# A change to a kernel

A Trainium2 kernel in Tile for eight cores. Each change is traced through the code before it is run; then its result is given, and at the end why.

## The inputs

From the reference program:

~~~python
D_MODEL = 1024
BATCH = 1
SEQ = 256
DEPTH = 2
CTX_LEN = 256
GRID_W = 64
NORM_EPS = 1e-6
N_BRANCHES = 3
GLA_HEADS = 4
GLA_DK = D_MODEL // (2 * GLA_HEADS)
GLA_DV = D_MODEL // GLA_HEADS
GLA_QK = GLA_HEADS * GLA_DK
GLA_V = GLA_HEADS * GLA_DV
GLA_RANK = 16
GLA_TEMP = 16.0
GLA_CHUNK = 64
HEAD_DIM = 128
ATT_Q_HEADS = D_MODEL // HEAD_DIM
ATT_KV_HEADS = ATT_Q_HEADS // 4
ATT_GROUP = ATT_Q_HEADS // ATT_KV_HEADS
ATT_Q = ATT_Q_HEADS * HEAD_DIM
ATT_KV = ATT_KV_HEADS * HEAD_DIM
ROPE_THETA = 10000.0
Q_BLOCK = 128
LRU_WIDTH = D_MODEL
LRU_BLOCKS = 8
LRU_BW = LRU_WIDTH // LRU_BLOCKS
LRU_C = 8.0
LRU_CONV = 4
LRU_CONV_LEFT = 2
D_FF = 2816
FFN_CONV = 3
FFN_CONV_LEFT = 1
IN_SPLITS = (GLA_QK, GLA_QK, GLA_V, GLA_V, GLA_RANK, GLA_RANK,
             ATT_Q, ATT_KV, ATT_KV, LRU_WIDTH, LRU_WIDTH, N_BRANCHES * D_MODEL)
D_IN = 2 * GLA_QK + 2 * GLA_V + 2 * GLA_RANK + ATT_Q + 2 * ATT_KV + 2 * LRU_WIDTH + N_BRANCHES * D_MODEL
~~~

The reference program's inputs, by name, type and shape, before any split over the cores:

~~~text
x: bfloat16 [1, 256, 1024]
c: bfloat16 [1, 1024]
ctx: bfloat16 [1, 256, 1024]
c_ctx: bfloat16 [1024]
w_ada: bfloat16 [2, 1024, 6144]
b_ada: bfloat16 [2, 6144]
norm_gains: bfloat16 [2, 4, 1024]
w_in: bfloat16 [2, 1024, 9760]
gla_w_decay: bfloat16 [2, 2, 16, 512]
gla_b_decay: bfloat16 [2, 2, 512]
gla_norm_g: bfloat16 [2, 1024]
att_q_norm_g: bfloat16 [2, 128]
att_k_norm_g: bfloat16 [2, 128]
lru_conv_w: bfloat16 [2, 4, 1024]
lru_conv_b: bfloat16 [2, 1024]
lru_w_gates: bfloat16 [2, 2, 2, 8, 128, 128]
lru_b_gates: bfloat16 [2, 2, 2, 1024]
lru_lambda: bfloat16 [2, 2, 1024]
w_branch: bfloat16 [2, 3, 1024, 1024]
w_out: bfloat16 [2, 1024, 1024]
ffn_w_up: bfloat16 [2, 1024, 5632]
ffn_conv_w: bfloat16 [2, 3, 5632]
ffn_conv_b: bfloat16 [2, 5632]
ffn_w_down: bfloat16 [2, 2816, 1024]
~~~

## The kernel

This version passes the check below. Parts that the changes do not touch are left out, as marked.

~~~python
import math
import ml_dtypes
import numpy as np
import concourse.bass as bass
from concourse import mybir
BF = mybir.dt.bfloat16
F32 = mybir.dt.float32
U8 = mybir.dt.uint8
ALU = mybir.AluOpType
AF = mybir.ActivationFunctionType
ET = mybir.EngineType
AX = mybir.AxisListType
ALL = ("core_a", "core_b", "hbm")
G8 = [list(range(8))]
D = 1024
EPS = 1e-6
MTS = (128, 128, 96)
NF, NB = 13, 16
# ... lines 19 to 36 left out
    ident = np.eye(128, dtype=np.float32).astype(bf)
    d = np.arange(128)
    axis, half, j = d // 64, (d % 64) // 32, d % 32
# ... lines 40 to 43 left out
    rope = np.concatenate([np.cos(ang), np.sin(ang)], axis=1).astype(bf)
    rot = np.zeros((128, 128), np.float32)
# ... lines 46 to 55 left out
    hs = ((p[:, None] // 32 == p[None, :] // 32) & (p[:, None] % 16 == p[None, :] % 16)).astype(np.float32)
    return hs, ident, rope, rot.astype(bf), np.concatenate([mf, mb], axis=1)
def kernel(tc, ins, outs):
    nc = tc.nc
    V, S, P, PE, SP = nc.vector, nc.scalar, nc.gpsimd, nc.tensor, nc.sync
# ... lines 61 to 69 left out
    with es:
        cst = es.enter_context(tc.sbuf_pool(name="cst", bufs=1))
        wp = es.enter_context(tc.sbuf_pool(name="wp", bufs=1))
        ap_ = es.enter_context(tc.sbuf_pool(name="act", bufs=1))
        tmp = es.enter_context(tc.sbuf_pool(name="tmp", bufs=1))
        sm = es.enter_context(tc.sbuf_pool(name="sm", bufs=3))
        ps = es.enter_context(tc.psum_pool(name="ps", bufs=8))
        def ft(name):
            return tmp.tile([128, 512], F32, name=name, tag="F", bufs=NF)
        def bt(name):
            return tmp.tile([128, 512], BF, name=name, tag="B", bufs=NB)
        def bank(dt=F32, shape=None, name="pst"):
            return ps.tile(shape or [128, 512], dt, name=name, tag="bank")
        xin = bt("xin")
        prow = cst.tile([92, 128], BF, name="prow")
        ident = cst.tile([128, 128], BF, name="ident")
        pida = S.partition_id()
        for t_ in range(2):
            for h_ in range(2):
                for q_, n_, p_, src in ((SP, 0, pid, "x"), (S, 64, pida, "ctx")):
                    xo = q_.snap(128 * t_ + 16 * p_)
# ... lines 91 to 113 stand in the diff
            "aq": 3104 + 128 * pid, "ak": 4128 + 128 * (pid // 4), "ly": 5664 + 128 * pid, "r": 2048 + 128 * pid,
            "g0": 6688 + 128 * pid, "g1": 7712 + 128 * pid, "g2": 8736 + 128 * pid,
        }
        win, wbr, wout, wup, wdn = {}, {}, {}, {}, {}
        snapped = {}
        def load_seg(l, n_, hold=None):
            w_ = {"lr": 32, "vv": 384}.get(n_, 128)
            t = wp.tile([128, 8, w_], BF, name="w_" + n_)
            win[l, n_] = t
            hold_(t[0:1, 0, 0:1], hold)
            for j, m_ in enumerate(("v0", "v1", "av") if n_ == "vv" else (n_,)):
                if m_ not in snapped:
                    snapped[m_] = offs[m_] if isinstance(offs[m_], int) else SP.snap(offs[m_])
                cw = min(w_, 128)
                SP.dma_start(
                    out=t[:, :, 128 * j:128 * j + cw],
                    in_=ins["w_in"][l, :, bass.ds(snapped[m_], cw)].rearrange("(k p) c -> p k c", p=128),
                )
        def load_br(l, hold=None):
# ... lines 133 to 138 left out
            t = wp.tile([128, D], BF, name="wout")
# ... lines 140 to 142 left out
        def load_up(l, hold=None):
            t = wp.tile([128, 8, 2, 352], BF, name="wup")
            wup[l] = t
            hold_(t[0:1, 0, 0, 0:1], hold)
            for gv in range(2):
                SP.dma_start(
                    out=t[:, :, gv, :],
                    in_=ins["ffn_w_up"][l, :, bass.ds(up_off + 2816 * gv, 352)].rearrange("(k p) c -> p k c", p=128),
                )
        def load_dn(l):
            t = wp.tile([128, 3, D], BF, name="wdn")
# ... lines 154 to 162 stand in the diff
            (10, 18, ins["lru_b_gates"].rearrange("l d g p -> (l d g) p")),
            (18, 22, ins["lru_lambda"].rearrange("l d p -> (l d) p")),
            (22, 26, ins["gla_b_decay"].rearrange("l d p -> (l d) p")),
            (8, 10, ins["lru_conv_b"][:, :]),
            (26, 28, ins["gla_norm_g"][:, :]),
# ... lines 168 to 178 stand in the diff
        V.memset(zeros[:], 0.0)
        atf = cst.tile([128, 512], BF, name="atf")
        atb = cst.tile([128, 512], BF, name="atb")
        V.memset(atf[:], 0.0)
# ... lines 183 to 191 stand in the diff
        V.memset(epsc[:, 2:3], 1e-18)
        V.memset(epsc[:, 3:4], -math.log(4.0))
        X = cst.tile([128, 512], F32, name="X")
        def allgather(dst, src, pattern, n=16):
            with tc.collective(replica_groups=G8, shared_outs=[dst], sems=1) as c:
                (r,) = c.sems
                c.remote_dma_broadcast_einops(dst, src, remote_sem=r, repeat=pattern)
                c.wait_inc(r, n, acquire=[dst])
        def alltoall(dst, src, pattern, n=16):
            with tc.collective(replica_groups=G8, shared_outs=[dst], sems=1) as c:
                (r,) = c.sems
                c.remote_dma_broadcast_einops(dst, src, remote_sem=r, rearrange=pattern)
                c.wait_inc(r, n, acquire=[dst])
        tset = lambda n_: S.preload_act_table_set(n_)
        SET_A, SET_B, SET_S, SET_C = "natural_log_exp_and_others", "exp_and_others", "softplus", "silu_and_others"
        def act(out, in_, f, **kw):
            return S.activation(out, in_, f, **kw)
        def row_rstd(ss, n, scale):
            p_ = bank(name="p_hs")
            PE.matmul(p_[0:n, 0:1], hsum[0:n, 0:n], ss, start=True, stop=True)
            u = sm.tile([128, 1], F32, name="rs_u")
            act(u[0:n, :], p_[0:n, 0:1], AF.Ln, scale=scale, bias=epsc[0:n, 0:1])
# ... lines 214 to 222 stand in the diff
            r = row_rstd(ss[0:n, :], n, 1.0 / 1024.0)
            xh = bt("xh")
            V.tensor_scalar(xh[0:n, :], src, r, None, ALU.mult)
            pt = bank(BF, [128, 4, 128], name="psT")
# ... lines 227 to 245 stand in the diff
            for k in range(8):
# ... lines 247 to 261 stand in the diff
        V.tensor_copy(par[:], p_par[:])
        bada = lambda l: par[:, 16 + 6 * l:22 + 6 * l]
        gain = lambda l, g: par[:, 28 + 32 * l + 8 * g:36 + 32 * l + 8 * g]
        ec = sm.tile([128, 16], F32, name="ec")
# ... lines 266 to 273 left out
        def mod_part(l):
            p_ = bank(F32, [128, 6, 2], name="psmod")
            mine = sm.tile([128, 6, 2], F32, name="mm", bufs=1)
            for j in range(6):
                for k in range(8):
                    PE.matmul(p_[:, j, :], wada[l][:, k, 128 * j:128 * j + 128], silc[:, k, :], start=(k == 0), stop=(k == 7))
            V.tensor_tensor(mine[:], p_[:], bada(l).unsqueeze(2).broadcast_to([128, 6, 2]), ALU.add)
            m = cst.tile([128, 8, 12], F32, name="mods", bufs=2)
            return m, mine
        def mod_view(m):
            return m[:].rearrange("p r f -> p (r f)").rearrange("p (v k s) -> p v k s", v=6, k=8)
# ... lines 285 to 288 left out
        def row_vec(m, j, l, g, fac, name):
# ... lines 290 to 293 left out
                V.tensor_copy(be[:, :, j_], bv[:, :, j_ // 2].rearrange("p (h k) -> p k h", h=2).unsqueeze(3).broadcast_to([128, 4, 2, 16]))
            p_ = bank(name="p_bv")
            for k in range(4):
                PE.matmul(p_[:, 128 * k:128 * k + 128], be[:, k].rearrange("p j h a -> p (j h a)"), ident[:], start=True, stop=True)
# ... lines 298 to 316 stand in the diff
                    SP.dma_start(out=wg[:, l], in_=ins["lru_w_gates"][l, :, :, 0].rearrange("d g i j -> i (d g) j"))
        rot = cst.tile([128, 128], BF, name="rot")
        rope = cst.tile([128, 2, 256], BF, name="rope")
        mask = cst.tile([128, 2, 512], U8, name="mask")
        SP.dma_start(out=mask[:], in_=d_mask[:, :].rearrange("p (a b) -> p a b", a=2))
        SP.dma_start(out=rot[:], in_=d_rot[:, :])
        SP.dma_start(out=rope[:], in_=d_rope[:, :].rearrange("p (a b) -> p a b", a=2))
# ... lines 324 to 327 left out
        SP.dma_start(out=frow[0:6], in_=fsl(ins["ffn_conv_w"].rearrange("l t c -> (l t) c")))
        SP.dma_start(out=frow[6:8], in_=fsl(ins["ffn_conv_b"]))
# ... lines 330 to 336 left out
        qn_g = lambda l: lpar[:, 28 + l:29 + l]
# ... lines 338 to 343 left out
        gkn = cst.tile([128, 2], F32, name="gkn")
# ... lines 345 to 351 left out
        V.tensor_scalar(ncoef[:], lsp[:], 4.0, None, ALU.mult)
        cdiag = cst.tile([128, 2, 4, 128], BF, name="cdiag")
        def make_cdiag(l):
            for k in range(4):
# ... lines 356 to 362 stand in the diff
                for m in range(3):
                    w_ = MTS[m]
                    PE.transpose(p_f[0:w_, 3 * gv + m, :], frow[:, gv, 128 * m:128 * m + w_], ident[0:8, 0:8])
# ... lines 366 to 388 stand in the diff
            nt = 512 - t0
            hN = modulated(hin, A1, S1)
            if l == 1:
                load_br(1, hN[0:1, 7, 0:1])
                load_out(1)
                load_up(1)
# ... lines 395 to 412 stand in the diff
                PE.matmul(p_z[:], wdec[:, l, dd, :], lr, start=True, stop=True)
                sp_ = ft("sp%d" % dd)
                act(sp_[:], p_z[:], AF.Softplus, scale=-1.0, bias=nbd[:, l, dd:dd + 1])
                sps.append(sp_)
            tset(SET_B)
            c0t = ft("cumf")
            V.tensor_tensor_scan(c0t[:], sps[0][:], zeros[:], 0.0, ALU.add, ALU.add)
# ... lines 420 to 426 stand in the diff
                PE.matmul(p_xc[:].rearrange("p (s t) -> p s t", s=2), cdiag[:, l, k, :], xpad[:, :, k:k + 256], start=(k == 0), stop=(k == 3))
            xc = bt("xc")
            act(xc[:], p_xc[:], AF.Identity, bias=conv_b(l))
            p_k = proj("k")
            tg = {}
            for dd in range(2):
                for g in range(2):
                    p_g = bank(name="p_gate")
                    PE.matmul(p_g[:], wg[:, l, 2 * dd + g, :], xc[:], start=True, stop=True)
# ... lines 436 to 442 stand in the diff
            db = ft("db")
            mids_f = c0t[:].rearrange("p (n t) -> p n t", n=4)[:, :, 63:64]
            mids_b = c1t[:, 0:512].rearrange("p (n t) -> p n t", n=4)[:, :, 64:65]
            midsub(df, c0t[:], mids_f.broadcast_to([128, 4, 128]))
# ... lines 447 to 464 left out
            qd, ki = [], []
            for dd in range(2):
                k_ = bt("ki%d" % dd)
                V.tensor_tensor(k_[:], p_k[:], E[dd][1][:], ALU.mult)
                q_ = bt("qd%d" % dd)
# ... lines 470 to 476 stand in the diff
            yw = ft("yw")
            V.scalar_tensor_tensor(yw[:, t0:], ysq[:, t0:], 1.0, p_y[:, t0:], ALU.add, ALU.mult)
            p_r = proj("r", need=True)
            rt = ft("rt")
# ... lines 481 to 483 left out
            la, lt = [], []
            for dd in range(2):
# ... lines 486 to 489 left out
                la.append(a)
                lt.append(t)
            yt = ft("yt")
            act(yt[:, t0:], yw[:, t0:], AF.Tanh, scale=0.7978845608028654)
# ... lines 494 to 500 stand in the diff
                V.scalar_tensor_tensor(gx[:], tg[dd, 1][:], 1.0, xc[:], ALU.add, ALU.mult)
                m2s.append(m2)
                gxs.append(gx)
# ... lines 504 to 510 stand in the diff
                act(lm[:], m2s[dd][:], AF.Ln, bias=epsc[:, 2:3])
# ... lines 512 to 525 stand in the diff
                    sl = slice(128 * n, 128 * n + 128)
                    PE.matmul(p_a[:, sl], ki[dd][:, sl], qd[dd][:, sl], start=True, stop=True)
                V.copy_predicated(at[:, t0:], mask[:, dd, t0:], p_a[:, t0:])
            p_kt = bank(BF, [128, 6, 128], name="p_kt")
            order = [(0, 0), (0, 1), (0, 2), (1, 1), (1, 0), (1, 3)]
            for j, (dd, n) in enumerate(order):
# ... lines 532 to 562 stand in the diff
            for st in range(3):
                for dd in range(2):
                    j = 3 * dd + st
                    if dd == 0:
                        p_u = bank(name="p_u")
# ... lines 568 to 572 left out
            for st in range(3):
                for dd in range(2):
# ... lines 575 to 579 left out
                        V.tensor_scalar(tb[:], pus[j], e_, None, ALU.mult)
                    else:
                        w_ = bt("wst")[:, 0:256]
                        V.tensor_tensor(w_, pus[j], prev[dd][:], ALU.add)
# ... lines 584 to 617 stand in the diff
                for n in range(n0, 4):
                    sl = slice(128 * n, 128 * n + 128)
                    parts = [(vt[:, n, vs], atf[:, sl]), (vt[:, n, vs], atb[:, sl])]
                    for dd in range(2):
                        if (dd, n) in T:
# ... lines 623 to 630 stand in the diff
                act(sq[:, t0:], p_ov[hf_][:, t0:], AF.Square)
                PE.matmul(p_s[:, t0:], ones[:], sq[:, t0:], start=(hf_ == 0), stop=(hf_ == 1))
            ln = ft("aln")
# ... lines 634 to 727 stand in the diff
                act(junk[0:nr, :], py, AF.Square, accum_out=ss[0:nr, :])
                t = ft("yb")
# ... lines 730 to 792 stand in the diff
                tset(SET_S)
            else:
                ob = bt("ob")
# ... lines 796 to 799 left out
        for j in range(2):
            for h_ in range(2):
                q_ = 32 * j + 16 * h_
                SP.dma_start(out=ov[j, h_], in_=oall[q_:q_ + 16, :, :])
~~~

## The check

Each version is built for the chip and then run in the instruction-level simulator with its race detector on. The run must end, and the outputs must be finite and agree with the reference within bounds. A version can fail by a data race, a semaphore race, a deadlock, NaN or inf, wrong values, a read of memory that it has not written, or a refusal by the build. The simulator fills memory that was never written with NaN and refuses most reads of bytes that still belong to an earlier tile. Tile gives a tile its slot at its first write; tiles of one tag take their slots in the order in which the code first writes them, while other ready work may be reordered; a deadlock over slots is found when the kernel is built.

## Change 1, to the kernel above

~~~diff
--- before.py
+++ after.py
@@ -91,23 +91,31 @@
                     r_ = n_ + 32 * t_ + 16 * h_
                     q_.dma_start(out=xin[r_:r_ + 16, :], in_=ins[src][0, bass.ds(xo, 16), 512 * h_:512 * h_ + 512])
         P.dma_start(out=ident[:], in_=d_id[:, :])
+        wada = {}
+        wada[0] = wp.tile([128, 8, 768], BF, name="wada")
+        def ada_part(l, h_):
+            return wada[l][:, 4 * h_:4 * h_ + 4, :], ins["w_ada"][l, 512 * h_:512 * h_ + 512, :].rearrange("(k p) c -> p k c", p=128)
+        o_, i_ = ada_part(0, 0)
+        P.dma_start(out=o_, in_=i_)
         P.dma_start(out=prow[0:8, :], in_=ins["c"][0, :].rearrange("(k p) -> k p", p=128))
         P.dma_start(out=prow[8:16, :], in_=ins["c_ctx"][:].rearrange("(k p) -> k p", p=128))
         P.dma_start(out=prow[16:28, :], in_=ins["b_ada"].rearrange("l (i q) -> (l i) q", i=6))
         P.dma_start(out=prow[28:92, :], in_=ins["norm_gains"].rearrange("l g (k p) -> (l g k) p", p=128))
         hsum = cst.tile([128, 128], F32, name="hsum")
         P.dma_start(out=hsum[:], in_=d_hs[:, :])
+        o_, i_ = ada_part(0, 1)
+        P.dma_start(out=o_, in_=i_)
         es.enter_context(tc.manual_schedule(engines={ET.Activation, ET.PE, ET.SP}))
         def hold_(t, hold):
             if hold is not None:
                 V.tensor_copy(t, hold)
-        wada = {}
         def load_ada(l, hold=None):
             t = wp.tile([128, 8, 768], BF, name="wada")
             hold_(t[0:1, 0, 0:1], hold)
+            wada[l] = t
             for h_ in range(2):
-                SP.dma_start(out=t[:, 4 * h_:4 * h_ + 4, :], in_=ins["w_ada"][l, 512 * h_:512 * h_ + 512, :].rearrange("(k p) c -> p k c", p=128))
-            wada[l] = t
+                o_, i_ = ada_part(l, h_)
+                SP.dma_start(out=o_, in_=i_)
         offs = {
             "lr": 3072, "lx": 4640 + 128 * pid, "q": 128 * (pid // 2), "k": 512 + 128 * (pid // 2),
             "v0": 1024 + 128 * pid, "v1": 1024 + 128 * (pid + 1 - 2 * (pid % 2)), "av": 4384 + 128 * (pid // 4),
@@ -154,9 +162,7 @@
             wdn[l] = t
             SP.dma_start(out=t[:, 0:2, :], in_=ins["ffn_w_down"][l, 0:256, :].rearrange("(m p) c -> p m c", p=128))
             SP.dma_start(out=t[0:96, 2, :], in_=ins["ffn_w_down"][l, 256:352, :])
-        load_ada(0)
         load_seg(0, "lr")
-        load_seg(0, "lx")
         lrow = cst.tile([32, 128], BF, name="lrow")
         for r0, r1, src in (
             (0, 8, ins["lru_conv_w"].rearrange("l t p -> (l t) p")),
@@ -168,11 +174,11 @@
             (28, 30, ins["att_q_norm_g"][:, :]),
             (30, 32, ins["att_k_norm_g"][:, :]),
         ):
-            P.dma_start(out=lrow[r0:r1, :], in_=src)
+            SP.dma_start(out=lrow[r0:r1, :], in_=src)
         wdec = cst.tile([32, 2, 2, 128], BF, name="wdec")
         V.memset(wdec[:], 0.0)
         for dd in range(2):
-            S.dma_start(out=wdec[16 * dd:16 * dd + 16, :, dd, :], in_=ins["gla_w_decay"][:, dd].rearrange("l r c -> r l c"))
+            SP.dma_start(out=wdec[16 * dd:16 * dd + 16, :, dd, :], in_=ins["gla_w_decay"][:, dd].rearrange("l r c -> r l c"))
         ones = cst.tile([128, 128], BF, name="ones")
         V.memset(ones[:], 1.0)
         zeros = cst.tile([128, 512], BF, name="zeros")
@@ -183,9 +189,6 @@
         V.memset(atb[:], 0.0)
         xpad = cst.tile([128, 2, 260], BF, name="xpad")
         V.memset(xpad[:], 0.0)
-        upads = [cst.tile([128, 2, 258], BF, name="upad%d" % i) for i in range(4)]
-        for t in upads:
-            V.memset(t[:], 0.0)
         epsc = cst.tile([128, 4], F32, name="epsc")
         V.memset(epsc[:, 0:1], EPS)
         V.memset(epsc[:, 1:2], 128.0 * EPS)
@@ -214,9 +217,18 @@
             r = sm.tile([128, 1], F32, name="rs_r")
             act(r[0:n, :], u[0:n, :], AF.Exp, scale=-0.5)
             return r[0:n, :]
-        def gathered(al, nj):
-            return al[:].rearrange("p r (k j a) -> p r k j a", k=8, a=16), nj
-        def norm_send(src, n, gather=True):
+        def warm(n):
+            p_ = bank(name="p_warm")
+            for _ in range(n):
+                PE.matmul(p_[:], ones[:], zeros[:], start=True, stop=True)
+        def exchange(parts):
+            with tc.collective(replica_groups=G8, shared_outs=[d_ for d_, _ in parts], sems=len(parts)) as c:
+                rs_ = list(c.sems)
+                for r_, (d_, s_) in zip(rs_, parts):
+                    c.remote_dma_broadcast_einops(d_, s_, remote_sem=r_, repeat="R p f -> S p R f")
+                for r_, (d_, s_) in zip(rs_, parts):
+                    c.wait_inc(r_, 16, acquire=[d_])
+        def norm_send(src, n, extra=None, nwarm=8):
             sq = bt("sq")
             ss = sm.tile([128, 1], F32, name="ss")
             act(sq[0:n, :], src, AF.Square, accum_out=ss[0:n, :])
@@ -227,19 +239,15 @@
             for k in range(4):
                 PE.transpose(pt[:, k, 0:n], xh[0:n, 128 * k:128 * k + 128], ident[0:n, 0:n])
             nj = n // 32
-            mine = tmp.tile([128, 8 * 16 * nj], BF, name="hTmine%d" % nj, bufs=1)
-            for h_ in range(2):
-                o = mine[:, 64 * nj * h_:64 * nj * h_ + 64 * nj].rearrange("p (k j a) -> p k j a", k=4, a=16)
-                i_ = pt[:, :, 0:n].rearrange("p k (j h a) -> p h k j a", h=2, a=16)[:, h_]
-                if h_ == 0:
-                    act(o, i_, AF.Copy)
-                else:
-                    V.tensor_copy(o, i_)
-            al = ap_.tile([128, 8, 8 * 16 * nj], BF, name="hTall", tag="hTall")
-            if not gather:
-                return al, mine, nj
-            allgather(al[:], mine[:], "R p f -> S p R f")
-            return gathered(al, nj)
+            mine = tmp.tile([128, 4 * n], BF, name="hTmine%d" % nj, bufs=1)
+            V.tensor_copy(mine[:].rearrange("p (k t) -> p k t", k=4), pt[:, :, 0:n])
+            al = ap_.tile([128, 8, 4 * n], BF, name="hTall", tag="hTall")
+            parts = [(al[:], mine[:])]
+            if extra is not None:
+                parts.append(extra())
+            exchange(parts)
+            warm(nwarm)
+            return al[:].rearrange("p r (k j h a) -> p r k j h a", k=4, h=2, a=16), nj
         def modulated(al_nj, A, Sh):
             al, nj = al_nj
             hN = ap_.tile([128, 8, 128 * nj], BF, name="hN", tag="hN")
@@ -247,15 +255,13 @@
                 for s in range(nj // 2):
                     t_ = 128 * (nj - 2) if s == 0 else 0
                     o = hN[:, k, t_:t_ + 256].rearrange("p (j r a) -> p j r a", j=2, r=8)
-                    i_ = al[:, :, k, 2 * s:2 * s + 2, :].rearrange("p r j a -> p j r a")
+                    i_ = al[:, :, k % 4, 2 * s:2 * s + 2, k // 4, :].rearrange("p r j a -> p j r a")
                     if k in (2, 5):
                         act(o, i_, AF.Identity, scale=A[:, k, s:s + 1], bias=Sh[:, k, s:s + 1])
                     else:
                         V.tensor_scalar(o, i_, A[:, k, s:s + 1], Sh[:, k, s:s + 1], ALU.mult, ALU.add)
             return hN
         tset(SET_A)
-        al0, mine0, nj0 = norm_send(xin[:], 128, gather=False)
-        V.tensor_copy(X[:], xin[:])
         p_par = bank(BF, [128, 92], name="p_par")
         PE.transpose(p_par[:], prow[:], ident[0:92, 0:92])
         par = cst.tile([128, 92], F32, name="par")
@@ -298,19 +304,18 @@
             B = cst.tile([128, 512], BF, name=name)
             act(B[:], p_[:], AF.Copy)
             return B
-        m0t, m0mine = mod_part(0)
-        with tc.collective(replica_groups=G8, shared_outs=[al0[:], m0t[:]], sems=2) as c:
-            r0, r1 = c.sems
-            c.remote_dma_broadcast_einops(al0[:], mine0[:], remote_sem=r0, repeat="R p f -> S p R f")
-            c.remote_dma_broadcast_einops(m0t[:], m0mine[:].rearrange("p a b -> p (a b)"), remote_sem=r1, repeat="R p f -> S p R f")
-            c.wait_inc(r0, 16, acquire=[al0[:]])
-            c.wait_inc(r1, 16, acquire=[m0t[:]])
-        h0 = gathered(al0, nj0)
+        def mods0():
+            mt_["t"], mine = mod_part(0)
+            return mt_["t"][:], mine[:].rearrange("p a b -> p (a b)")
+        mt_ = {}
+        h0 = norm_send(xin[:], 128, mods0, 12)
+        V.tensor_copy(X[:], xin[:])
+        m0t = mt_["t"]
         m0 = mod_view(m0t)
         A1, S1 = scale_vec(m0, 1, 0, 0, "A1_0"), m0[:, 0]
         late = m0t[0:1, 7, 0:1]
-        for n_ in ("q", "k", "ly", "r", "vv", "aq", "ak", "g2", "g1", "g0"):
-            load_seg(0, n_, late if n_ == "q" else None)
+        for n_ in ("lx", "q", "k", "ly", "r", "aq", "ak", "vv", "g2", "g0", "g1"):
+            load_seg(0, n_, late if n_ == "lx" else None)
             if n_ == "q":
                 wg = cst.tile([128, 2, 4, 128], BF, name="wg")
                 for l in range(2):
@@ -356,7 +361,6 @@
                 V.tensor_scalar(cdiag[:, l, k, :], ident[:], lpar[:, 4 * l + k:4 * l + k + 1], None, ALU.mult)
         make_cdiag(0)
         fpar = cst.tile([128, 6, 8], F32, name="fpar")
-        fdiag = {}
         def make_fpar():
             p_f = bank(BF, [128, 6, 8], name="p_f")
             for gv in range(2):
@@ -366,23 +370,15 @@
             for gv in range(2):
                 V.tensor_copy(fpar[:, 3 * gv:3 * gv + 2, :], p_f[:, 3 * gv:3 * gv + 2, :])
                 V.tensor_copy(fpar[0:96, 3 * gv + 2, :], p_f[0:96, 3 * gv + 2, :])
-        def make_fdiag(l):
-            t = cst.tile([128, 18, 128], BF, name="fdiag")
-            for gv in range(2):
-                for tap in range(3):
-                    for m in range(3):
-                        w_ = MTS[m]
-                        V.tensor_scalar(t[0:w_, (gv * 3 + m) * 3 + tap, 0:w_], ident[0:w_, 0:w_],
-                                        fpar[0:w_, 3 * gv + m, 3 * l + tap:3 * l + tap + 1], None, ALU.mult)
-            fdiag[l] = t
         rows = {}
         def mods_rest(l, m):
             rows[l] = (row_vec(m, 2, l, 1, 0.5, "B1_%d" % l), scale_vec(m, 4, l, 2, "A2_%d" % l), m[:, 3], row_vec(m, 5, l, 3, 1.0, "B2_%d" % l))
         hin = h0
-        pend = ["lr", "lx", "q", "k", "ly", "r", "vv", "aq", "ak", "g2", "g1", "g0"]
-        def next_seg(l, hold):
-            if l == 0 and pend:
-                load_seg(1, pend.pop(0), hold)
+        pend = ["lr", "lx", "q", "k", "ly", "r", "aq", "ak", "vv", "g2", "g0", "g1"]
+        def next_segs(l, n, hold):
+            if l == 0:
+                for i in range(n):
+                    load_seg(1, pend.pop(0), hold if i == 0 else None)
         for l in range(2):
             last = l == 1
             t0 = 256 if last else 0
@@ -395,18 +391,18 @@
                 load_dn(1)
             def lhs_tok(k, i):
                 return hN[:, k, 128 * i:128 * i + 128]
-            def proj(name, need=False):
-                w_ = 32 if name == "lr" else 128
-                p_ = bank(name="pj_" + name)
+            def proj(*names, need=False):
                 f0 = t0 if need else 0
-                W = win[l, name]
+                ps_ = [bank(name="pj_" + n_) for n_ in names]
                 for k in range(8):
-                    PE.matmul(p_[0:w_, f0:], W[:, k, :], hN[:, k, f0:], start=(k == 0), stop=(k == 7))
-                return p_
-            p_lr = proj("lr")
+                    for n_, p_ in zip(names, ps_):
+                        w_ = 32 if n_ == "lr" else 128
+                        PE.matmul(p_[0:w_, f0:], win[l, n_][:, k, :], hN[:, k, f0:], start=(k == 0), stop=(k == 7))
+                return ps_ if len(names) > 1 else ps_[0]
+            p_lr, p_lx = proj("lr", "lx")
             lr = bt("lr")[0:32, :]
             V.tensor_copy(lr, p_lr[0:32, :])
-            p_lx = proj("lx")
+            act(xpad[:, :, 2:258], p_lx[:].rearrange("p (s t) -> p s t", s=2), AF.Copy)
             sps = []
             for dd in range(2):
                 p_z = bank(name="pz%d" % dd)
@@ -420,7 +416,6 @@
             c1t = tmp.tile([128, 513], F32, name="cumb", bufs=1)
             V.memset(c1t[:, 0:1], 0.0)
             V.tensor_tensor_scan(c1t[:, 1:513], sps[1][:], zeros[:], 0.0, ALU.add, ALU.add)
-            act(xpad[:, :, 2:258], p_lx[:].rearrange("p (s t) -> p s t", s=2), AF.Copy)
             p_q = proj("q", need=True)
             p_xc = bank(name="p_xc")
             for k in range(4):
@@ -436,7 +431,6 @@
                     t = (ft if g == 0 else bt)("tg%d%d" % (dd, g))
                     act(t[:], p_g[:], AF.Tanh, scale=0.5, bias=hbg[:, l, 2 * dd + g:2 * dd + g + 1])
                     tg[dd, g] = t
-            next_seg(l, tg[1, 1][0:1, 0:1])
             def midsub(dst, src, mids):
                 V.tensor_tensor(dst[:].rearrange("p (n t) -> p n t", n=4), src.rearrange("p (n t) -> p n t", n=4), mids, ALU.subtract)
             df = ft("df")
@@ -470,7 +464,6 @@
                 V.scalar_tensor_tensor(q_[:, t0:], p_q[:, t0:], 128.0 ** -0.5, E[dd][0][:, t0:], ALU.mult, ALU.mult)
                 qd.append(q_)
                 ki.append(k_)
-            next_seg(l, qd[1][0:1, 511:512])
             p_y = proj("ly", need=True)
             ysq = ft("ysq")
             act(ysq[:, t0:], p_y[:, t0:], AF.Square, scale=math.sqrt(0.044715))
@@ -494,7 +487,7 @@
             m2s, gxs = [], []
             for dd in range(2):
                 a2 = ft("a2")
-                act(a2[:], la[dd][:], AF.Square)
+                P.tensor_tensor(a2[:], la[dd][:], la[dd][:], ALU.mult)
                 m2 = ft("m2%d" % dd)
                 V.scalar_tensor_tensor(m2[:], a2[:], 1.0, lt[dd][:], ALU.add, ALU.mult)
                 gx = bt("gx%d" % dd)
@@ -504,7 +497,65 @@
             gy = bt("gy")
             V.scalar_tensor_tensor(gy[:, t0:], yt[:, t0:], 1.0, p_y[:, t0:], ALU.add, ALU.mult)
             tset(SET_A)
-            next_seg(l, gy[0:1, 511:512])
+            vt = tmp.tile([128, 4, 384], BF, name="vt", bufs=1)
+            def v_tile(i):
+                p_v = bank(name="p_v")
+                for k in range(8):
+                    PE.matmul(p_v[:, 0:384], lhs_tok(k, i), win[l, "vv"][:, k, :], start=(k == 0), stop=(k == 7))
+                if i < 2:
+                    V.tensor_copy(vt[:, i, :], p_v[:, 0:384])
+                else:
+                    act(vt[:, i, :], p_v[:, 0:384], AF.Copy)
+            allb = {}
+            def gather_branch(i, t):
+                d_ = ap_.tile([128, 8, nt], BF, name="ball%d" % i, tag=("shA", "shB", "shC")[i])
+                allgather(d_[:], t[:, t0:], "R p f -> S p R f")
+                allb[i] = d_
+            tgs = {}
+            pgs = {}
+            def gate_proj(i):
+                pgs[i] = proj("g%d" % i, need=True)
+            def gate_act(i):
+                t = bt("tgm%d" % i)
+                act(t[:, t0:], pgs[i][:, t0:], AF.Tanh, scale=0.5)
+                tgs[i] = t
+            qk = {}
+            def qk_sq(nm, p_, f0):
+                sq = bt("asq")
+                act(sq[:, f0:], p_[:, f0:], AF.Square)
+                p_s = bank(name="p_ss")
+                PE.matmul(p_s[:, f0:], ones[:], sq[:, f0:], start=True, stop=True)
+                return p_s
+            def qk_norm(nm, p_, p_s, gap, f0):
+                ln = ft("aln")
+                act(ln[:, f0:], p_s[:, f0:], AF.Ln, bias=epsc[:, 1:2])
+                rr = ft("arr")
+                act(rr[:, f0:], ln[:, f0:], AF.Exp, scale=-0.5)
+                xn = bt("xn" + nm)
+                V.scalar_tensor_tensor(xn[:, f0:], p_[:, f0:], gap, rr[:, f0:], ALU.mult, ALU.mult)
+                qk[nm] = xn
+            def qk_rope(nm):
+                xn = qk[nm]
+                p_rot = bank(name="p_rot")
+                PE.matmul(p_rot[:, 0:256], rot[:], xn[:, 256:512], start=True, stop=True)
+                t1 = bt("rp1")[:, 0:256]
+                V.tensor_tensor(t1, xn[:, 256:512], rope[:, 0, :], ALU.mult)
+                t2 = bt("rp2")[:, 0:256]
+                V.tensor_tensor(t2, p_rot[:, 0:256], rope[:, 1, :], ALU.mult)
+                V.tensor_tensor(xn[:, 256:512], t1, t2, ALU.add)
+            n0 = t0 // 128
+            p_aq = proj("aq", need=True)
+            p_ak = proj("ak")
+            v_tile(0)
+            ps_q = qk_sq("q", p_aq, t0)
+            ps_k = qk_sq("k", p_ak, 0)
+            qk_norm("q", p_aq, ps_q, qn_g(l), t0)
+            v_tile(1)
+            qk_norm("k", p_ak, ps_k, gkn[:, l:l + 1], 0)
+            v_tile(2)
+            qk_rope("q")
+            v_tile(3)
+            qk_rope("k")
             srs = []
             for dd in range(2):
                 lm = ft("lm")
@@ -512,14 +563,6 @@
                 sr = bt("sr%d" % dd)
                 act(sr[:], lm[:], AF.Exp, scale=0.5, bias=epsc[:, 3:4])
                 srs.append(sr)
-            vt = tmp.tile([128, 4, 384], BF, name="vt", bufs=1)
-            for i in range(4):
-                p_v = bank(name="p_v")
-                for k in range(8):
-                    PE.matmul(p_v[:, 0:384], lhs_tok(k, i), win[l, "vv"][:, k, :], start=(k == 0), stop=(k == 7))
-                act(vt[:, i, :], p_v[:, 0:384], AF.Copy)
-            p_aq = proj("aq", need=True)
-            n0 = t0 // 128
             for dd, at in ((0, atf), (1, atb)):
                 p_a = bank(name="p_att")
                 for n in range(n0, 4):
@@ -532,31 +575,18 @@
                 PE.transpose(p_kt[:, j, :], ki[dd][:, 128 * n:128 * n + 128], ident[:])
             kt_ = tmp.tile([128, 6, 128], BF, name="kt_", bufs=1)
             V.tensor_copy(kt_[:], p_kt[:])
-            p_ak = proj("ak")
-            hs = []
-            for dd in range(2):
-                u = bt("u")
-                V.tensor_tensor(u[:], srs[dd][:], gxs[dd][:], ALU.mult)
-                h = bt("hs%d" % dd)
-                if dd == 0:
-                    V.tensor_tensor_scan(h[:], la[dd][:], u[:], 0.0, ALU.mult, ALU.add)
-                else:
-                    hf = ft("hsf")[:, 0:256]
-                    V.tensor_tensor_scan(hf[:, ::-1], la[dd][:, 0:256][:, ::-1], u[:, 0:256][:, ::-1], 0.0, ALU.mult, ALU.add)
-                    if not last:
-                        V.tensor_copy(h[:, 0:256], hf)
-                    V.tensor_tensor_scan(h[:, 256:512][:, ::-1], la[dd][:, 256:512][:, ::-1], u[:, 256:512][:, ::-1], hf[:, 0:1], ALU.mult, ALU.add)
-                hs.append(h)
-            V.tensor_tensor(hs[0][:, t0:], hs[0][:, t0:], hs[1][:, t0:], ALU.add)
-            brL = ap_.tile([128, 512], BF, name="br2")
-            V.tensor_tensor(brL[:, t0:], hs[0][:, t0:], gy[:, t0:], ALU.mult)
-            allb = {}
-            def gather_branch(i, t):
-                d_ = ap_.tile([128, 8, nt], BF, name="ball%d" % i, tag=("shA", "shB", "shC")[i])
-                allgather(d_[:], t[:, t0:], "R p f -> S p R f")
-                allb[i] = d_
-            gather_branch(2, brL)
-            next_seg(l, brL[0:1, 511:512])
+            PT = ap_.tile([128, 4, 512], BF, name="PT", tag="shD")
+            scs = {}
+            for i in range(3, n0 - 1, -1):
+                nk = 256 if i < 2 else 512
+                p_s = bank(name="p_sc")
+                PE.matmul(p_s[:, 0:nk], qk["q"][:, 128 * i:128 * i + 128], qk["k"][:, 0:nk], start=True, stop=True)
+                nm_ = sm.tile([128, 1], F32, name="nmax", bufs=4)
+                V.tensor_reduce(nm_[:], p_s[:, 0:nk], op=ALU.max, axis=AX.X, negate=True)
+                pr = bt("prob")
+                sm_ = sm.tile([128, 1], F32, name="ssum", bufs=4)
+                act(pr[:, 0:nk], p_s[:, 0:nk], AF.Exp, bias=nm_[:], accum_out=sm_[:])
+                scs[i] = (nk, pr, sm_)
             T = {}
             prev = {}
             pus = {}
@@ -584,34 +614,17 @@
                         V.tensor_scalar(tb[:], w_, e_, None, ALU.mult)
                     prev[dd] = tb
                     T[dd, nxt] = tb
-            qk = {}
-            def qk_sq(nm, p_, f0):
-                sq = bt("asq")
-                act(sq[:, f0:], p_[:, f0:], AF.Square)
-                p_s = bank(name="p_ss")
-                PE.matmul(p_s[:, f0:], ones[:], sq[:, f0:], start=True, stop=True)
-                return p_s
-            def qk_norm(nm, p_, p_s, gap, f0):
-                ln = ft("aln")
-                act(ln[:, f0:], p_s[:, f0:], AF.Ln, bias=epsc[:, 1:2])
-                rr = ft("arr")
-                act(rr[:, f0:], ln[:, f0:], AF.Exp, scale=-0.5)
-                xn = bt("xn" + nm)
-                V.scalar_tensor_tensor(xn[:, f0:], p_[:, f0:], gap, rr[:, f0:], ALU.mult, ALU.mult)
-                qk[nm] = xn
-            def qk_rope(nm):
-                xn = qk[nm]
-                p_rot = bank(name="p_rot")
-                PE.matmul(p_rot[:, 0:256], rot[:], xn[:, 256:512], start=True, stop=True)
-                t1 = bt("rp1")[:, 0:256]
-                V.tensor_tensor(t1, xn[:, 256:512], rope[:, 0, :], ALU.mult)
-                t2 = bt("rp2")[:, 0:256]
-                V.tensor_tensor(t2, p_rot[:, 0:256], rope[:, 1, :], ALU.mult)
-                V.tensor_tensor(xn[:, 256:512], t1, t2, ALU.add)
-            ps_q = qk_sq("q", p_aq, t0)
-            ps_k = qk_sq("k", p_ak, 0)
-            qk_norm("q", p_aq, ps_q, qn_g(l), t0)
-            qk_norm("k", p_ak, ps_k, gkn[:, l:l + 1], 0)
+            gate_proj(1)
+            for i in range(3, n0 - 1, -1):
+                nk, pr, sm_ = scs[i]
+                ri = sm.tile([128, 1], F32, name="rinv")
+                V.reciprocal(ri[:], sm_[:])
+                pn = bt("probn")
+                V.tensor_scalar(pn[:, 0:nk], pr[:, 0:nk], ri[:], None, ALU.mult)
+                p_t = bank(BF, [128, 4, 128], name="p_pt")
+                for kt in range(nk // 128):
+                    PE.transpose(p_t[:, kt, :], pn[:, 128 * kt:128 * kt + 128], ident[:])
+                V.tensor_copy(PT[:, 0:nk // 128, 128 * i:128 * i + 128], p_t[:, 0:nk // 128, :])
             p_ov = [bank(name="p_ov0"), bank(name="p_ov1")]
             for hf_ in range(2):
                 vs = slice(128 * hf_, 128 * hf_ + 128)
@@ -623,8 +636,33 @@
                             parts.append((T[dd, n][:, vs], qd[dd][:, sl]))
                     for j, (a_, b_) in enumerate(parts):
                         PE.matmul(p_ov[hf_][:, sl], a_, b_, start=(j == 0), stop=(j == len(parts) - 1))
-            qk_rope("q")
-            qk_rope("k")
+            p_o = bank(name="p_ao")
+            for kt in range(4):
+                PE.matmul(p_o[:, 256:512], vt[:, kt, 256:384], PT[:, kt, 256:512], start=(kt == 0), stop=(kt == 3))
+            if not last:
+                for kt in range(2):
+                    PE.matmul(p_o[:, 0:256], vt[:, kt, 256:384], PT[:, kt, 0:256], start=(kt == 0), stop=(kt == 1))
+            brA = ap_.tile([128, 512], BF, name="br1")
+            act(brA[:, t0:], p_o[:, t0:], AF.Copy)
+            gather_branch(1, brA)
+            hs = []
+            for dd in range(2):
+                u = bt("u")
+                V.tensor_tensor(u[:], srs[dd][:], gxs[dd][:], ALU.mult)
+                h = bt("hs%d" % dd)
+                if dd == 0:
+                    V.tensor_tensor_scan(h[:], la[dd][:], u[:], 0.0, ALU.mult, ALU.add)
+                else:
+                    hf = ft("hsf")[:, 0:256]
+                    V.tensor_tensor_scan(hf[:, ::-1], la[dd][:, 0:256][:, ::-1], u[:, 0:256][:, ::-1], 0.0, ALU.mult, ALU.add)
+                    if not last:
+                        V.tensor_copy(h[:, 0:256], hf)
+                    V.tensor_tensor_scan(h[:, 256:512][:, ::-1], la[dd][:, 256:512][:, ::-1], u[:, 256:512][:, ::-1], hf[:, 0:1], ALU.mult, ALU.add)
+                hs.append(h)
+            V.tensor_tensor(hs[0][:, t0:], hs[0][:, t0:], hs[1][:, t0:], ALU.add)
+            brL = ap_.tile([128, 512], BF, name="br2")
+            V.tensor_tensor(brL[:, t0:], hs[0][:, t0:], gy[:, t0:], ALU.mult)
+            gather_branch(2, brL)
             p_s = bank(name="p_gss")
             for hf_ in range(2):
                 sq = bt("asq")
@@ -634,94 +672,70 @@
             act(ln[:, t0:], p_s[:, t0:], AF.Ln, scale=1.0 / 256.0, bias=epsc[:, 0:1])
             rr = ft("arr")
             act(rr[:, t0:], ln[:, t0:], AF.Exp, scale=-0.5)
-            tset(SET_B)
             on = bt("on")
             V.scalar_tensor_tensor(on[:, t0:], p_ov[0][:, t0:], g8[:, l, :], rr[:, t0:], ALU.mult, ALU.mult)
             brG = ap_.tile([128, 512], BF, name="br0")
             V.tensor_tensor(brG[:, t0:], on[:, t0:], rs[:, t0:], ALU.mult)
             gather_branch(0, brG)
-            PT = ap_.tile([128, 4, 512], BF, name="PT", tag="shD")
-            tgs = {}
-            def gate(i):
-                p_ = proj("g%d" % i, need=True)
-                t = bt("tgm%d" % i)
-                act(t[:, t0:], p_[:, t0:], AF.Tanh, scale=0.5)
-                tgs[i] = t
-            scs = {}
-            for i in range(3, n0 - 1, -1):
-                nk = 256 if i < 2 else 512
-                p_s = bank(name="p_sc")
-                PE.matmul(p_s[:, 0:nk], qk["q"][:, 128 * i:128 * i + 128], qk["k"][:, 0:nk], start=True, stop=True)
-                nm_ = sm.tile([128, 1], F32, name="nmax", bufs=4)
-                V.tensor_reduce(nm_[:], p_s[:, 0:nk], op=ALU.max, axis=AX.X, negate=True)
-                pr = bt("prob")
-                sm_ = sm.tile([128, 1], F32, name="ssum", bufs=4)
-                act(pr[:, 0:nk], p_s[:, 0:nk], AF.Exp, bias=nm_[:], accum_out=sm_[:])
-                scs[i] = (nk, pr, sm_)
-            gate(2)
-            gate(0)
-            for i in range(3, n0 - 1, -1):
-                nk, pr, sm_ = scs[i]
-                ri = sm.tile([128, 1], F32, name="rinv")
-                V.reciprocal(ri[:], sm_[:])
-                pn = bt("probn")
-                V.tensor_scalar(pn[:, 0:nk], pr[:, 0:nk], ri[:], None, ALU.mult)
-                p_t = bank(BF, [128, 4, 128], name="p_pt")
-                for kt in range(nk // 128):
-                    PE.transpose(p_t[:, kt, :], pn[:, 128 * kt:128 * kt + 128], ident[:])
-                V.tensor_copy(PT[:, 0:nk // 128, 128 * i:128 * i + 128], p_t[:, 0:nk // 128, :])
-            p_o = bank(name="p_ao")
-            for kt in range(4):
-                PE.matmul(p_o[:, 256:512], vt[:, kt, 256:384], PT[:, kt, 256:512], start=(kt == 0), stop=(kt == 3))
-            if not last:
-                for kt in range(2):
-                    PE.matmul(p_o[:, 0:256], vt[:, kt, 256:384], PT[:, kt, 0:256], start=(kt == 0), stop=(kt == 1))
-            brA = ap_.tile([128, 512], BF, name="br1")
-            act(brA[:, t0:], p_o[:, t0:], AF.Copy)
-            gather_branch(1, brA)
-            gate(1)
-            if l == 0:
-                mods_rest(0, m0)
-                make_fpar()
-                make_fdiag(0)
-            tset(SET_A)
-            if l == 1:
-                make_fdiag(1)
+            tset(SET_B)
+            gate_proj(2)
+            gate_act(1)
+            gate_act(2)
+            gate_proj(0)
+            gate_act(0)
             acc = None
             ntile = nt // 128
             nr = 32 * ntile
             mixd = bt("mixd")
-            for i in (2, 0, 1):
+            for n_, i in enumerate((1, 2, 0)):
                 p_b = bank(name="p_b%d" % i)
                 for c_ in range(8):
                     PE.matmul(p_b[:, t0:], wbr[l][:, i, c_, :], allb[i][:, c_, :], start=(c_ == 0), stop=(c_ == 7))
                 t = ft("mx%d" % i)
                 V.scalar_tensor_tensor(t[:, t0:], tgs[i][:, t0:], 1.0, p_b[:, t0:], ALU.add, ALU.mult)
-                if acc is None:
+                if n_ == 0:
                     acc = t
-                elif i == 0:
-                    V.tensor_tensor(acc[:, t0:], acc[:, t0:], t[:, t0:], ALU.add)
                 else:
-                    V.tensor_tensor(mixd[:, t0:], acc[:, t0:], t[:, t0:], ALU.add)
-            def reduce_scatter(parts):
+                    o_ = acc if n_ == 1 else mixd
+                    V.tensor_tensor(o_[:, t0:], acc[:, t0:], t[:, t0:], ALU.add)
+            tset(SET_A)
+            if l == 0:
+                load_ada(1, allb[0][0:1, 7, 0:1])
+            def reduce_scatter(parts, npre, window):
                 ysd = ap_.tile([128, 2 * ntile, 512], BF, name="ysd", tag="shA")
                 yrc = ap_.tile([128, 8, 512], BF, name="yrc", tag="shB")
-                for j in range(ntile):
-                    i_ = (j + 2) % 4
-                    for h_ in range(2):
-                        p_ = bank(name="p_rs")
-                        pr_ = parts(i_, h_)
-                        for q_, (a_, b_) in enumerate(pr_):
-                            PE.matmul(p_[:], a_, b_, start=(q_ == 0), stop=(q_ == len(pr_) - 1))
-                        if h_ == 0:
-                            act(ysd[:, 2 * j, :], p_[:], AF.Copy)
-                        else:
-                            V.tensor_copy(ysd[:, 2 * j + 1, :], p_[:])
-                alltoall(yrc[0:nr, :, :], ysd[:], "R (S a) q c -> S (q a) R c")
+                todo = []
+                for q_ in range(2 * ntile):
+                    i_ = (q_ // 2 + 2) % 4
+                    todo.append([None, parts(i_, q_ % 2)])
+                def mms(q_, a_, b_):
+                    if todo[q_][0] is None:
+                        todo[q_][0] = bank(name="p_rs")
+                    pr_ = todo[q_][1]
+                    for n_ in range(a_, min(b_, len(pr_))):
+                        PE.matmul(todo[q_][0][:], pr_[n_][0], pr_[n_][1], start=(n_ == 0), stop=(n_ == len(pr_) - 1))
+                for q_ in range(npre):
+                    mms(q_, 0, 2)
+                for q_ in range(2 * ntile):
+                    mms(q_, 2 if q_ < npre else 0, 3)
+                    if q_ % 2 == 0:
+                        act(ysd[:, q_, :], todo[q_][0][:], AF.Copy)
+                    else:
+                        V.tensor_copy(ysd[:, q_, :], todo[q_][0][:])
+                hr = nr // 2
+                cuts = [(yrc[hr * u_:hr * u_ + hr, :, :], ysd[:, ntile * u_:ntile * u_ + ntile, :]) for u_ in range(2)]
+                with tc.collective(replica_groups=G8, shared_outs=[d_ for d_, _ in cuts], sems=2) as c:
+                    rs_ = list(c.sems)
+                    for r_, (d_, s_) in zip(rs_, cuts):
+                        c.remote_dma_broadcast_einops(d_, s_, remote_sem=r_, rearrange="R (S a) q c -> S (q a) R c")
+                    for r_, (d_, s_) in zip(rs_, cuts):
+                        c.wait_inc(r_, 16, acquire=[d_])
+                window()
+                warm(6)
                 py = bank(name="p_y")
                 for r_ in range(8):
                     PE.matmul(py[0:nr, :], ident[0:nr, 0:nr], yrc[0:nr, r_, :], start=(r_ == 0), stop=(r_ == 7))
-                return py[0:nr, :]
+                return py[0:nr, :], yrc[0:1, 0, 0:1]
             def post(py, B, scale, dst):
                 ss = sm.tile([128, 1], F32, name="ss2")
                 junk = bt("junk")
@@ -730,63 +744,53 @@
                 V.tensor_tensor(t[0:nr, :], py, B[0:nr, :], ALU.mult)
                 r = row_rstd(ss[0:nr, :], nr, scale)
                 V.scalar_tensor_tensor(dst, t[0:nr, :], r, X[0:nr, :], ALU.mult, ALU.add)
+            def mix_window():
+                if l == 0:
+                    mods_rest(0, m0)
+                    make_fpar()
+            py, got = reduce_scatter(lambda i_, h_: [(mixd[:, 128 * i_:128 * i_ + 128], wout[l][:, 512 * h_:512 * h_ + 512])], 0, mix_window)
+            next_segs(l, 4, got)
             B1, A2, S2, B2 = rows[l]
-            py = reduce_scatter(lambda i_, h_: [(mixd[:, 128 * i_:128 * i_ + 128], wout[l][:, 512 * h_:512 * h_ + 512])])
             post(py, B1, 1.0 / 4096.0, X[0:nr, :])
-            h2 = norm_send(X[0:nr, :], nr)
+            def mods1():
+                mt_["t"], mine = mod_part(1)
+                return mt_["t"][:], mine[:].rearrange("p a b -> p (a b)")
+            h2 = norm_send(X[0:nr, :], nr, mods1 if l == 0 else None)
             tset(SET_C)
             hF = modulated(h2, A2, S2)
-            if l == 0:
-                load_ada(1, hF[0:1, 0, 0:1])
-                while pend:
-                    next_seg(0, None)
+            next_segs(l, 5, hF[0:1, 0, 0:1])
             sg = nt // 256
             actT = tmp.tile([128, 3, 512], BF, name="actT")
-            ups = {}
-            def up_tile(m):
+            seg = lambda ap: ap.rearrange("p (s t) -> p s t", s=sg)
+            for m in range(3):
                 mw = MTS[m]
+                pu = [bank(name="p_up0"), bank(name="p_up1")]
+                for k in range(8):
+                    for gv in range(2):
+                        PE.matmul(pu[gv][0:mw, 0:nt], wup[l][:, k, gv, 128 * m:128 * m + mw], hF[:, k, :], start=(k == 0), stop=(k == 7))
+                cv = []
                 for gv in range(2):
-                    p_u = bank(name="p_up")
-                    for k in range(8):
-                        PE.matmul(p_u[0:mw, 0:nt], wup[l][:, k, gv, 128 * m:128 * m + mw], hF[:, k, :], start=(k == 0), stop=(k == 7))
-                    up_ = upads[(2 * m + gv) % 4]
-                    slot = up_[0:mw, 0:sg, 1:257]
-                    src = p_u[0:mw, 0:nt].rearrange("p (s t) -> p s t", s=sg)
-                    if gv == 0:
-                        act(slot, src, AF.Copy)
-                    else:
-                        V.tensor_copy(slot, src)
-                    ups[m, gv] = up_
-            def conv_tile(m):
-                mw = MTS[m]
-                uc = []
-                for gv in range(2):
-                    up_ = ups[m, gv]
-                    p_c = bank(name="p_cv")
-                    for tap in range(3):
-                        PE.matmul(p_c[0:mw, 0:nt].rearrange("p (s t) -> p s t", s=sg),
-                                  fdiag[l][0:mw, (gv * 3 + m) * 3 + tap, 0:mw],
-                                  up_[0:mw, 0:sg, tap:tap + 256], start=(tap == 0), stop=(tap == 2))
-                    uc.append(p_c)
+                    fp = lambda j: fpar[0:mw, 3 * gv + m, j:j + 1]
+                    c_ = ft("cv%d" % gv)
+                    act(c_[0:mw, 0:nt], pu[gv][0:mw, 0:nt], AF.Identity, scale=fp(3 * l + 1), bias=fp(6 + l))
+                    cs, us = seg(c_[0:mw, 0:nt]), seg(pu[gv][0:mw, 0:nt])
+                    V.scalar_tensor_tensor(cs[:, :, 1:256], us[:, :, 0:255], fp(3 * l), cs[:, :, 1:256], ALU.mult, ALU.add)
+                    V.scalar_tensor_tensor(cs[:, :, 0:255], us[:, :, 1:256], fp(3 * l + 2), cs[:, :, 0:255], ALU.mult, ALU.add)
+                    cv.append(c_)
                 sg_t = bt("silg")
-                act(sg_t[0:mw, 0:nt], uc[0][0:mw, 0:nt], AF.Silu, bias=fpar[0:mw, m, 6 + l:7 + l])
-                V.scalar_tensor_tensor(actT[0:mw, m, t0:512], uc[1][0:mw, 0:nt], fpar[0:mw, 3 + m, 6 + l:7 + l], sg_t[0:mw, 0:nt], ALU.add, ALU.mult)
-            up_tile(0)
-            up_tile(1)
-            conv_tile(0)
-            up_tile(2)
-            conv_tile(1)
-            conv_tile(2)
+                act(sg_t[0:mw, 0:nt], cv[0][0:mw, 0:nt], AF.Silu)
+                V.tensor_tensor(actT[0:mw, m, t0:512], cv[1][0:mw, 0:nt], sg_t[0:mw, 0:nt], ALU.mult)
             tset(SET_A)
+            def ffn_window():
+                if l == 0:
+                    mods_rest(1, mod_view(mt_["t"]))
             if l == 0:
-                m1t, m1mine = mod_part(1)
-                allgather(m1t[:], m1mine[:].rearrange("p a b -> p (a b)"), "R p f -> S p R f")
-                m1 = mod_view(m1t)
+                m1 = mod_view(mt_["t"])
                 A1, S1 = scale_vec(m1, 1, 1, 0, "A1_1"), m1[:, 0]
-                mods_rest(1, m1)
-                make_cdiag(1)
-            py = reduce_scatter(lambda i_, h_: [
-                (actT[0:MTS[m], m, 128 * i_:128 * i_ + 128], wdn[l][0:MTS[m], m, 512 * h_:512 * h_ + 512]) for m in range(3)])
+            py, got = reduce_scatter(lambda i_, h_: [
+                (actT[0:MTS[m], m, 128 * i_:128 * i_ + 128], wdn[l][0:MTS[m], m, 512 * h_:512 * h_ + 512]) for m in range(3)],
+                5 if l == 0 else 4, ffn_window)
+            next_segs(l, 3, got)
             if l == 0:
                 post(py, B2, 1.0 / 1024.0, X[:])
                 hin = norm_send(X[:], 128)
~~~

### Trace

1. The hunks in order.
   - Start: `wada[0]` is loaded on the gpsimd queue in two halves; `load_ada` uses `ada_part`; the lrow and wdec loads move to SP; `upads` go.
   - `norm_send`: new `warm`, `exchange` and `extra`; `mine` becomes [128, 4n] in (k, t) order; `modulated` indexes `k % 4` and `k // 4`.
   - Prologue: `mods0` runs inside `norm_send`; the segment order changes; `fdiag` and `make_fdiag` go; `next_segs` replaces `next_seg`.
   - Layer: `proj` takes several names; the xpad copy moves up; a2 moves to GpSimd; the V, q/k, score and gate work is reordered over tags "bank", "B" and "F".
   - Mixing: branch order is 1, 2, 0; `load_ada(1, ...)` follows; `reduce_scatter` uses `npre`, a window and two cuts.
   - FFN: the conv is done by one activation and two vector ops on `fpar`; `mod_part(1)` moves into `norm_send`; the old closing `if l == 0` block is rewritten.

2. Does the new gather layout map back correctly? For n = 128, `mine` holds 4 x 128 columns, and t = 32j + 16h + a. `modulated` reads `al[:, :, k % 4, 2 * s:2 * s + 2, k // 4, :]`, so k = 5 takes h = 1, k' = 1. The removed code wrote h outermost over four k', so k = 4h + k', which is the same. For n = 64, nj is 2 and al is [128, 8, 256]; only s = 0 runs. The mapping closes.

3. Are `warm` and `mods0` fed? `ones` and `zeros` have memsets ahead of `norm_send`. `wada[0]` gets k 0-3 and 4-7 from the two gpsimd loads. `p_warm` is written with `start=True` each time and never read. `mt_ = {}` is assigned before `norm_send(xin[:], 128, mods0, 12)` calls the closure. These close.

4. Do segment loads cover layer 1? `pend` has 12 names; `next_segs` takes 4, 5 and 3, hence all 12. The first four are lr, lx, q, k, whose layer 0 readers come earlier; g2, g0, g1 come after the gate projections. `load_ada(1, allb[0][0:1, 7, 0:1])` precedes `mods1`, which reads `wada[1]`. Closed.

5. Can PSUM slots run out? After `gate_proj(1)`, p_g1 stays live until `gate_act(1)`. With p_ov0, p_ov1, p_ao and p_gss that is 5 of 8, leaving room for rotating p_pt tiles. In the FFN, `npre` = 5 opens five p_rs banks with the two p_up banks of m = 2 possibly live: 7 of 8. Bank 5 is requested only after q_ = 0 to 4 reach their third matmul, whose actT tile depends on the p_up pair and not on a later bank. For l = 1, `2 * ntile` is 4 and `npre` is 4. No cycle appears.

6. Can tag "B" run out at 16? At the scores, qd0, qd1, gx0, gx1, gy, sr0, sr1 are live, with rs (its allocation is left out), xnq, xnk and four prob tiles: 14 at most. The `tb` tiles are consumed whole against 256-wide `w_`, so they are not 512-wide B tiles. `wst` makes 15. The xn tiles end at the scores. No excess follows from the printed lines.

7. Are the two cuts equal to the old exchange? For l = 0, hr = 64, and ysd slices 0-3 and 4-7 go to rows 0-63 and 64-127; row = 16 * q_ + a in both versions. For l = 1, hr = 32 with slices 0-1 and 2-3. Two semaphores, each waited at 16, with both destinations acquired. Closed.

8. Is the new FFN conv legal? `V.scalar_tensor_tensor(cs[:, :, 1:256], us[:, :, 0:255], fp(3 * l), cs[:, :, 1:256], ...)` has one PSUM tensor, us, and one SBUF tensor. The PSUM page of the Trainium skill allows VectorE at most one PSUM tensor input. Taps: out[t] gets u[t-1], u[t], u[t+1] with per-sequence edges cut. The bias is added once, by `fp(6 + l)`. For a2, GpSimd reads and writes SBUF ft tiles. Both close.

9. Removed blocks: what else did they do? The old block in the l = 0 FFN ended with:
   `mods_rest(1, m1)`
   `make_cdiag(1)`
   `mods_rest(1, ...)` reappears in `ffn_window`. Does `make_cdiag(1)` reappear? The added lines contain `m1 = mod_view(mt_["t"])` and `A1, S1 = ...` only. The hunk round the definition keeps `make_cdiag(0)` alone. The printed `if l == 1` block calls `load_br`, `load_out`, `load_up` and `load_dn`.

10. Who writes `cdiag[:, 1]`? The tile is `cst.tile([128, 2, 4, 128], BF, name="cdiag")` with bufs=1. Its only printed writer is `V.tensor_scalar(cdiag[:, l, k, :], ident[:], ...)` in `make_cdiag`. With l = 0, k = 0 to 3 it fills columns 0-511 of each partition. Columns 512-1023 get nothing. No memset of cdiag is printed. Left-out lines were passing code in which `make_cdiag(1)` served this half, and none of them was edited.

11. Who reads it? `PE.matmul(p_xc[:]..., cdiag[:, l, k, :], xpad[:, :, k:k + 256], start=(k == 0), stop=(k == 3))`. For l = 0 the first to last trips read written columns. For l = 1, k = 0 reads columns 512-639 on 128 partitions, never written. The simulator holds NaN there. The read is reached on every schedule, and it needs no race.

12. Weighing: layouts, slots, segments and exchanges closed on the printed lines. The certain fault is the layer 1 conv matmul reading the half of cdiag whose only builder call was deleted. It should show first as a read of memory never written. The forecast is a failure by that read.

Verdict before the run: it reads memory that it has not written, or goes out of bounds (chance of passing: 4 in 100).

### Result

The version read memory that it had not written, or went out of bounds.

~~~text
concourse.bass_interp.WorkerFailure: Worker process crashed during simulation: 2 (exit code 1), 3 (exit code 1), 4 (exit code 1), 5 (exit code 1), 6 (exit code 1), 7 (exit code 1), 8 (exit code 1)
Worker 2 raised RuntimeError: Attempt to read data for sbuf tensor cdiag_345 (id: 63) accessed memory that's uninitialized
(The other workers' errors are in this exception's `raised`, and on stderr.)
~~~

## Trying a fix

Steps 9 to 11 found this fault: the message's `cdiag_345` is the `cdiag` tile, whose half `cdiag[:, 1]` lost its only builder call, `make_cdiag(1)`. The layer 1 `p_xc` matmul reads it. Workers 2 to 8 are listed, and only worker 2's error is shown.

~~~diff
--- before.py
+++ after.py
@@ -785,4 +785,5 @@
                 if l == 0:
                     mods_rest(1, mod_view(mt_["t"]))
+                    make_cdiag(1)
             if l == 0:
                 m1 = mod_view(mt_["t"])
~~~

The window runs in layer 0, so four vector ops fill columns 512 to 1023 of `cdiag` ahead of the layer 1 matmuls, which wait for them. Their sources `ident` and `lpar` are already in use, and `cdiag` is a constant tile, so no slot and no space is added. The risk left is in the rest of layer 1, which the first fault hid: the 64-row exchange. By the printed lines it closes. Chance of passing: 88 in 100.

The patched version passed the check.

The pass confirms the cause and shows no second fault behind it; the patched version was not run on a chip. The added call cures the fault, because layer 1 now gets its convolution weights. It gives up no part of the change and only adds four vector ops to the FFN window. The `if l == 0` block after the `A1, S1` line would serve as well. No hunk was tested alone, so the pass speaks for the hunks together.

## Why change 1 failed

The rule comes from the check: bytes must be written before they are read. The old `if l == 0` block protected the layer 1 half, since it built it at the end of the layer 0 FFN, before the layer 1 pass that reads it. That the refused operand is the first layer 1 matmul is likely; the message gives no instruction.

By the code, a chip would be harmed too: the layer 1 LRU convolution would use whatever those SBUF bytes held as weights. That is not run.

The trace in hindsight. The forecast was right, and steps 9 to 11 decided it. Recounted, the 12 segments (4 + 5 + 3) and columns 512-639 hold.

Step 9 is false in "The added lines contain `m1 = mod_view(mt_["t"])` and `A1, S1 = ...` only": the `A1, S1` line is unchanged context, not added.

Step 8's "SBUF ft tiles" rests on left-out lines for `la`, and step 6's remark on `tb` and its place for `rs` on left-out allocations. The patched version keeps that code and passed, so the build found no slot deadlock there and the simulator no refusal; for the chip that is not run.

To carry over. When a change dissolves a per-layer block and rehomes its calls, check each removed call for a new home or for the loss of its last reader, and check that each layer's slice of a shared constant tile is written before that layer reads it.
